# A change to a kernel

A Trainium2 kernel in raw Bass. Each change is traced through the code before it is run; then its result is given, and at the end why.

## The inputs

From the reference program:

~~~python
D_MODEL = 1024
BATCH = 1
SEQ = 512
DEPTH = 2
HEAD_DIM = 64
A_WIDTH = D_MODEL // 2
A_HEADS = A_WIDTH // HEAD_DIM
CHUNK = 128
B_WIDTH = D_MODEL // 2
CONV_WIDTH = 31
IN_WIDTH = 2 * A_WIDTH + 2 * B_WIDTH
ATTN_HEADS = D_MODEL // HEAD_DIM
DILATED_PATTERNS = ((128, 1), (512, 4), (2048, 16))
BLOCK = 128
ROPE_THETA = 10000.0
D_FF = 2816
FFN_CONV_WIDTH = 3
EPS = 1e-6
NEG = -1e30
NSA_Q_HEADS = 6
NSA_KV_HEADS = 2
NSA_HPG = NSA_Q_HEADS // NSA_KV_HEADS
NSA_WIDTH = NSA_Q_HEADS * HEAD_DIM
N_BRANCH = 3
NSA_KV_COLS = N_BRANCH * 2 * NSA_KV_HEADS * HEAD_DIM
CMP_BLOCK = 32
CMP_STRIDE = 16
CMP_HIDDEN = 64
SEL_BLOCK = 64
SEL_TOP_N = 16
WINDOW = 512
FORCE_SCORE = 1.0e4
GLA_HEADS = 6
GLA_DK = 32
GLA_DV = 64
GLA_WIDTH = GLA_HEADS * GLA_DV
GLA_GATE_RANK = 16
GLA_GATE_NORM = 16.0
GLA_CHUNK = 64
POOL_WINDOWS = (2, 4, 8, 16)
POOL_GROUPS = 4
POOL_GROUP = 64
POOL_WIDTH = POOL_GROUPS * POOL_GROUP
MIX_WIDTH = NSA_WIDTH + GLA_WIDTH + POOL_WIDTH
D_FF_2 = 4 * D_MODEL
def setup_inputs(seed=0):
    out = dict(first_inputs(seed))
    for name, value in second_inputs(seed + 1).items():
        if name != "x":
            out[name + "_2"] = value
    return out
def setup_inputs(seed=0):
    import zlib
    import numpy as np
    out = dict(_drawn_inputs(seed))
    spreads = {}
    factors = {'even_norm_g': 2.928,
     'even_b_in': 2.966,
     'even_v_ln_g': 8.0,
     'even_v_ln_b': 8.0,
     'even_b_s': 5.792,
     'even_conv_ln_g': 4.707,
     'even_conv_ln_b': 5.315,
     'odd_norm_g': 8.0,
     'ffn_norm_g': 2.909,
     'ffn_conv_b': 2.888,
     'cmp_pos_2': 22.687,
     'gla_b_gate_2': 8.0,
     'gla_norm_g_2': 23.32,
     'pool_scale_2': 22.406,
     'cmp_w1_2': 2.687}
    for name, (base, spread) in spreads.items():
        noise = np.random.default_rng([zlib.crc32(name.encode()), seed]).standard_normal(out[name].shape)
        drawn = base * np.exp(spread * noise) if base else spread * noise
        out[name] = jnp.asarray(drawn.astype(out[name].dtype))
    for name, factor in factors.items():
        out[name] = (out[name] * factor).astype(out[name].dtype)
    return out
~~~

## The kernel

This version passes the check below. Parts that the changes do not touch are left out, as marked.

~~~python
from contextlib import ExitStack
import numpy as np
import concourse.bass as bass
from concourse import mybir
F32 = mybir.dt.float32
F32R = mybir.dt.float32r
I32 = mybir.dt.int32
ALU = mybir.AluOpType
ACT = mybir.ActivationFunctionType
AX = mybir.AxisListType
P = 128
T = 512
TT = T // P
D = 1024
DC = D // P
X_PARTS = 4
HALF = D // 2
HC = HALF // P
TAPS = 31
# ... lines 20 to 32 left out
GLA_CHUNK = 64
GLA_CHUNKS = T // GLA_CHUNK
DEPTH2 = 2
# ... lines 36 to 38 left out
ALPHA = float((2 * DEPTH2) ** 0.25)
# ... lines 40 to 44 left out
RANK = 16
# ... lines 46 to 48 left out
GATE_ROW = 32
# ... lines 50 to 62 left out
OUTS = {"even": (E_OUT, 4, 4), "f0": (F_DOWN[0], 0, FC), "odd": (O_OUT, 0, PAIRS), "f1": (F_DOWN[1], 0, FC)}
for _l in range(DEPTH2):
# ... lines 65 to 80 left out
for _l in range(DEPTH2):
    VECS += [(f"gla_norm_g{_l}", 3), (f"pool_scale{_l}", 2), (f"ln1_g{_l}", DC), (f"ln1_b{_l}", DC),
             (f"ln2_g{_l}", DC), (f"ln2_b{_l}", DC)]
VEC_AT = {}
VEC_COLS = 0
for _n, _w in VECS:
    VEC_AT[_n] = VEC_COLS
    VEC_COLS += _w
VEC_EVEN = VEC_AT["odd_norm_g"]
TABLES = [("identity", P), ("ones", P), ("eps", 2), ("swap2", P), ("cumulate", P), ("head_mean", P),
          ("dilated", T), ("causal", T), ("cos", T), ("sin", T), ("cos2", T), ("sin2", T),
          ("cmp_mask", TT * N_CMP), ("inv_count", 2 * POOL_PAD),
          ("inv_window", 2), ("bias_row", 1), ("gla_mask", P)]
TAB_AT = {}
TAB_COLS = 0
for _n, _w in TABLES:
    TAB_AT[_n] = (TAB_COLS, _w)
    TAB_COLS += _w
TAB_EVEN = TAB_AT["swap2"][0]
# ... lines 100 to 105 left out
LAYER_NORMS = [f"ln{a}_{l}" for l in range(DEPTH2) for a in (1, 2)]
ADD = {n: 2 * HC + 1 + i for i, n in enumerate(LAYER_NORMS)}
ORDER = (2, 3, 4, 5, 6, 7, 0, 1)
CENT = {n: 2 * HC + DC * i for i, n in enumerate(LAYER_NORMS)}
PART = {n: 1 + i for i, n in enumerate(["f0", "odd", "f1", "final"] + LAYER_NORMS)}
NORM, _at = {}, 0
for _i, (_n, _w) in enumerate([("even", DC), ("v", HC), ("conv", HC), ("f0", DC), ("odd", DC), ("f1", DC), ("final", DC)]
# ... lines 113 to 118 stand in the diff
    _at += _w
H_FILL = {n: DC * i for i, n in enumerate(
    ["even", "even_out", "f0", "odd", "f1"] + [f"{a}{l}" for l in range(DEPTH2) for a in ("in", "out", "up")])}
XR = {n: DC * i for i, n in enumerate(
    ["f0", "odd", "f1", "final"] + [f"{a}{l}" for l in range(DEPTH2) for a in ("ln1_", "half", "ln2_")])}
def z_bank(s):
    return (s + (s >= Z_OG)) % 2
def make_tables():
    t = {}
    i = np.arange(P)
    t["identity"] = np.eye(P)
    t["ones"] = np.ones((P, P))
    t["eps"] = np.tile([EPS, LN_EPS], (P, 1))
    swap2 = np.zeros((P, P))
    half, half2 = HD // 2, 8
    for base in (0, HD):
        for d in range(half2):
            swap2[base + half2 + d, base + d] = -1.0
            swap2[base + d, base + half2 + d] = 1.0
    t["swap2"] = swap2
    pos = np.arange(T, dtype=np.float32)
    inv = (np.float32(10000.0) ** (-np.arange(half, dtype=np.float32) / np.float32(half))).astype(np.float32)
# ... lines 141 to 143 left out
    inv2 = (np.float32(500000.0) ** (-np.arange(half2, dtype=np.float32) * np.float32(2.0) / np.float32(16))).astype(np.float32)
    ang2 = (pos[None, :] * inv2[:, None]).astype(np.float32)
    cos2, sin2 = np.ones((HD, T)), np.zeros((HD, T))
# ... lines 147 to 149 left out
    same = (i[:, None] // GLA_CHUNK) == (i[None, :] // GLA_CHUNK)
    t["cumulate"] = same & (i[:, None] <= i[None, :])
    t["gla_mask"] = same & (i[:, None] <= i[None, :])
    t["head_mean"] = ((i[:, None] // HD) == (i[None, :] // HD)) / HD
    dist = P * (3 - np.arange(T)[None, :] // P) + i[:, None] - np.arange(T)[None, :] % P
# ... lines 155 to 158 left out
    token = P * np.arange(TT)[None, :, None] + i[:, None, None]
    last = CMP_STRIDE * np.arange(N_CMP)[None, None, :] + CMP_BLOCK - 1
    t["cmp_mask"] = np.where(last <= token, 0.0, BIG).reshape(P, TT * N_CMP)
    count, window = np.zeros((P, 2, POOL_PAD)), np.zeros((P, 2))
    for g, w in enumerate((2, 4, 8, 16)):
        rows = slice(HD * (g % 2), HD * (g % 2) + HD)
        count[rows, g // 2, :] = 1.0 / np.minimum(np.arange(POOL_PAD) + 1, w)
# ... lines 166 to 168 left out
    return np.concatenate([np.asarray(t[n], np.float32).reshape(P, w) for n, w in TABLES], axis=1)
def program(nc, wstream, xt, vecs, tables, spatial_w, spatial_b, gate_w, pool_w, cmp_w1, cmp_w2, cmp_p, out):
    with ExitStack() as ctx:
        def sb(name, shape, dt=F32, scope=ctx):
            return scope.enter_context(nc.sbuf_tensor(name, shape, dt))
        def sem(name):
            return ctx.enter_context(nc.semaphore(name))
        PS = ctx.enter_context(nc.psum_tensor("PS", [P, 8, T], F32))
        TAB = sb("TAB", [P, TAB_COLS])
        sb("FILL", [P, TAB_FILL])
        X = sb("X", [P, DC, T])
# ... lines 180 to 185 left out
        RSTD = sb("RSTD", [P, T])
        STD = sb("STD", [P, T])
        VEC = sb("VEC", [P, VEC_COLS])
        WARM = sb("WARM", [P, len(NORM)])
        def vec(name, j=0):
            return VEC[:, VEC_AT[name] + j:VEC_AT[name] + j + 1]
        def tab(name):
            at, w = TAB_AT[name]
            return TAB[:, at:at + w]
        with ExitStack() as even:
            NB = sb("NB", [P, DC, T], scope=even)
            CB = sb("CB", [P, HC, PAD + T], scope=even)
# ... lines 198 to 200 left out
            V = sb("V", [P, HC, T], scope=even)
# ... lines 202 to 207 left out
            RSTDV = sb("RSTDV", [P, T], scope=even)
        TAPD = Y[:].rearrange("p a b -> p (a b)")[:, 0:TAPS * P].rearrange("p (k m) -> p k m", m=P)
        with ExitStack() as ffn:
            sb("FILLF", [P, SCOPE_FILL], scope=ffn)
            NBF = sb("NBF", [P, DC, T], scope=ffn)
# ... lines 213 to 218 left out
        with ExitStack() as odd:
# ... lines 220 to 232 left out
            PB = sb("PB", [P, 2, 1280], scope=odd)
# ... lines 234 to 237 left out
        with ExitStack() as mixer:
# ... lines 239 to 264 left out
            PU = sb("PU", [P, 2, POOL_PAD + T], scope=mixer)
# ... lines 266 to 283 left out
        def keys_high(b, e, rows=slice(0, P)):
# ... lines 285 to 290 left out
        with ExitStack() as ffn2:
            sb("FILL2", [P, SCOPE_FILL], scope=ffn2)
            NB2 = sb("NB2", [P, DC, T], scope=ffn2)
# ... lines 294 to 306 left out
        y_done = sem("y_done")
        x_ready = sem("x_ready")
        h_hi = sem("h_hi")
        h_lo = sem("h_lo")
        n_sq = sem("n_sq")
        n_part = sem("n_part")
        n_sum = sem("n_sum")
# ... lines 314 to 319 stand in the diff
        e_z = sem("e_z")
        e_sig = sem("e_sig")
        e_glu = sem("e_glu")
        e_gelu = sem("e_gelu")
        e_conv = sem("e_conv")
        e_diag = sem("e_diag")
        e_conv3 = sem("e_conv3")
# ... lines 327 to 415 left out
        ROW_AT = {3: 0, 2: 512, 0: 896, 1: 1024}
# ... lines 417 to 424 left out
        def _(sp):
            def load_x(n):
                w = DC // X_PARTS
                sp.dma_start(X[:, n * w:(n + 1) * w, :], xt[:, n * w:(n + 1) * w, :]).then_inc(x_loaded[n], 16)
# ... lines 429 to 443 left out
            for n in range(DC):
                sp.wait_ge(x_new, DC * (2 * DEPTH2 - 1) + n + 1)
                sp.dma_start(out[:, n, :], X[:, n, :]).then_inc(out_stored, 16)
            sp.wait_ge(out_stored, 16 * DC)
        @block.gpsimd
        def _(pool):
# ... lines 450 to 453 left out
            def fold(dst, src, last, ready, at):
                for n in range(1, last + 1):
                    pool.wait_ge(ready, at + n + 1)
# ... lines 457 to 459 left out
                ins.then_inc(n_part, 1)
            def fold_squares(buf, nm, last=DC - 1):
                fold(buf[:, 0, :], buf, last, n_sq, NORM[nm][0])
            def fold_x(nm):
                fold(MU[:], X, DC - 2, x_ready, XR[nm])
            pool.wait_ge(r_loaded, 32)
            fold_squares(NBF, "f0")
            fold_squares(NBO, "odd")
            fold_squares(NBF, "f1")
            fold_squares(NBF, "final", DC - 2)
            for l in range(DEPTH2):
                pool.wait_ge(tile_done, L_IN[l])
                for dst, src in ((GW, gate_w), (PW, pool_w), (W2, cmp_w2), (CP, cmp_p), (W1, cmp_w1)):
                    pool.dma_start(dst[:], src[l]).then_inc(m_loaded, 16)
                pool.memset(PU[:, :, 0:POOL_PAD], 0.0)
                pool.memset(AT[:], 0.0).then_inc(m_zero, 1)
                for n in range(2):
# ... lines 477 to 479 left out
                    src, width = PU[:, n, :], 1
                    for dst in (PA, PD) if n == 0 else (PA, PD, PA, PD):
                        first = 2 * width - 1
                        pool.tensor_tensor(dst[:, first:], src[:, first:], src[:, first - width:POOL_PAD + T - width], ALU.add)
                        pool.drain()
                        src, width = dst, 2 * width
                    for half, win in ((0, PA), (1, PD)):
                        rows = slice(half * HD, (half + 1) * HD)
                        early = tab("inv_count")[rows, n * POOL_PAD:(n + 1) * POOL_PAD]
                        pool.tensor_tensor(win[rows, 0:POOL_PAD], win[rows, POOL_PAD:2 * POOL_PAD], early, ALU.mult)
                        pool.drain()
                        pool.tensor_scalar(win[rows, 2 * POOL_PAD:], win[rows, 2 * POOL_PAD:],
                                           tab("inv_window")[rows, n:n + 1], None, ALU.mult)
# ... lines 493 to 502 left out
        def _(act):
            def split_hi(i, c, first=False):
                b = c % 2
                act.wait_ge(w_loaded[b], 16 * (i + c // 2 + 1))
                if not first:
                    act.wait_ge(tile_done, 2 * i + c - 1)
                act.activation(WH[:, b, :], RAW[:, b, :], ACT.Copy).then_inc(w_hi, 1)
            def squares(buf, src, order, ready, base):
                for q, n in enumerate(order):
                    act.wait_ge(ready, base + q + 1)
                    act.activation(buf[:, n, :], src[:, n, :], ACT.Square).then_inc(n_sq, 1)
            def bring_root(nm):
                n = NORM[nm][1]
                act.activation(WARM[:, n:n + 1], tab("ones")[:, 0:1], ACT.Sqrt)
            def root(nm, bank, width):
# ... lines 518 to 524 stand in the diff
                    act.activation(HH[:, n, :], buf[:, n, :], ACT.Copy).then_inc(h_hi, 1)
            def fill_scaled(buf, gain, waits):
                for n in range(DC):
                    act.wait_ge(*waits[n])
                    high_scaled(n, gain)
                    square(buf, n)
            def high_scaled(n, gain):
                act.activation(HH[:, n, :], X[:, n, :], ACT.Identity, scale=vec(gain, n)).then_inc(h_hi, 1)
            def square(buf, n):
                act.activation(buf[:, n, :], X[:, n, :], ACT.Square).then_inc(n_sq, 1)
            def new_x(nm, n):
                act.wait_ge(x_ready, XR[nm] + n + 1)
            split_hi(0, 0, first=True)
            act.wait_ge(c_loaded, 32)
            bring_root("even")
            fill_scaled(NB, "even_norm_g", [(x_loaded[n * X_PARTS // DC], 16) for n in range(DC)])
            split_hi(0, 1, first=True)
            root("even", 2, D)
            for j in range(HC):
# ... lines 544 to 548 left out
                act.activation(SIG[:], ZE[:, 1, :], ACT.Sigmoid, bias=vec("even_b_in", 12 + j)).then_inc(e_sig, 1)
            def gelu(s):
                j = s - 2 * HC
                act.wait_ge(e_z, s + 1)
                dst = V[:, j, :] if j < HC else U[:, j - HC, :]
                act.activation(dst, ZE[:, s % 2, :], ACT.Gelu_apprx_tanh,
                               bias=vec("even_b_in", 4 + j if j < HC else j - HC)).then_inc(e_gelu, 1)
# ... lines 556 to 558 left out
            for j in range(HC):
# ... lines 560 to 562 left out
                for k in range(*DIAG_PARTS[j:j + 2]):
                    ins = act.activation(TAPD[:, k, :], tab("identity"), ACT.Identity,
                                         scale=vec("even_conv_w", (HC - 1) * TAPS + k))
                ins.then_inc(e_diag, 1)
            squares(NB, V, range(HC), n_cent, 0)
# ... lines 568 to 571 left out
            for n in range(HC):
                act.wait_ge(n_row, ROWS["v"] + n + 1)
                act.activation(V[:, n, :], NB[:, n, :], ACT.Identity, scale=vec("even_v_ln_g", n),
                               bias=vec("even_v_ln_b", n)).then_inc(e_vaff, 1)
# ... lines 576 to 584 left out
            act.activation(CONV[:, HC - 1, :], PS[:, 7, :], ACT.Identity, bias=vec("even_conv_b", HC - 1)).then_inc(e_kept3, 1)
# ... lines 586 to 593 left out
            for n in range(HC):
                if n % 2 == 0:
                    split_hi(0, E_OUT + 2 + n // 2)
                act.wait_ge(n_row, ROWS["conv"] + n + 1)
                act.activation(Y[:, HC + n, :], NB[:, n, :], ACT.Silu, scale=vec("even_conv_ln_g", n),
                               bias=vec("even_conv_ln_b", n))
# ... lines 600 to 614 left out
            def conv_ffn(l):
# ... lines 616 to 619 left out
                def last_tap(i, b, first=False):
# ... lines 621 to 624 left out
                    act.activation(ACCS[:, b, :], ZF[:, b, :], ACT.Identity, scale=w[:, 2:3], bias=w[:, 3:4]).then_inc(f_acc, 1)
# ... lines 626 to 655 left out
            def exps(u, PB=PB, NEGMAX=NEGMAX, SUM=SUM):
                for q, i in enumerate(ROW_ORDER):
                    for e in range(2):
                        w = (i + 1) * P
                        act.wait_ge(at_max, 8 * u + 2 * q + e + 1)
                        row = PB[:, e, ROW_AT[i]:ROW_AT[i] + w]
                        act.activation(row, row, ACT.Exp, scale=-1.0, bias=NEGMAX[:, 4 * e + i:4 * e + i + 1],
                                       accum_out=SUM[:, 4 * e + i:4 * e + i + 1]).then_inc(at_exp, 1)
            def keep_pt(u, PT=PT):
                for e in range(2):
                    for part, cols in enumerate((slice(0, T), slice(T, 1280))):
                        act.wait_ge(at_pt, 4 * u + 2 * e + part + 1)
                        act.activation(PT[:, e, cols], head_banks(e)[:, cols], ACT.Copy).then_inc(at_ptc, 1)
# ... lines 669 to 740 left out
            def layer_norm(nm, fill):
# ... lines 742 to 744 left out
                bias = nm.replace("_", "_b")
                for n in range(DC):
                    act.wait_ge(n_row, ROWS[nm] + n + 1)
                    if fill is not None:
                        act.activation(HH[:, n, :], NB2[:, n, :], ACT.Identity, bias=vec(bias, n)).then_inc(h_hi, 1)
                    act.activation(X[:, n, :], NB2[:, n, :], ACT.Identity, bias=vec(bias, n)).then_inc(x_new, 1)
            def mix_layer(l):
# ... lines 752 to 786 left out
                def gate_logs():
# ... lines 788 to 793 left out
                    act.activation(LS[:], LS[:], ACT.Ln, bias=1.0).then_inc(g_soft, 1)
# ... lines 795 to 808 left out
                def inverse():
                    act.wait_ge(g_q, l + 1)
                    act.activation(GA[:], BC[:], ACT.Exp, scale=-1.0).then_inc(g_inv, 1)
# ... lines 812 to 822 left out
                def cmp_exp(jj):
                    act.wait_ge(c_sm, 2 * (NSA_PAIRS * l + jj) + 2)
                    act.activation(PC[:], PC[:], ACT.Exp, scale=-1.0).then_inc(c_x, 1)
# ... lines 826 to 847 left out
                def gla_root(n):
                    act.wait_ge(g_ms, 3 * l + n + 1)
                    act.wait_ge(g_ki, l + 1)
                    act.activation(SD[n], PS[:, 4, :], ACT.Sqrt, bias=tab("eps")[:, 0:1]).then_inc(g_sd, 1)
# ... lines 852 to 978 left out
        def _(pe):
            def project(i, c, bank=None):
                b = c % 2
                bank = b if bank is None else bank
                pe.wait_ge(w_lo, 2 * i + c + 1)
                for k in range(DC):
                    w = slice(k * P, (k + 1) * P)
                    pe.matmul(PS[:, bank, :], WH[:, b, w], HH[:, k, :], start=(k == 0), stop=False)
                    pe.matmul(PS[:, bank, :], WH[:, b, w], HL[:, k, :], start=False, stop=False)
                    last = pe.matmul(PS[:, bank, :], WL[:, b, w], HH[:, k, :], start=False, stop=(k == DC - 1))
                    if k == DC - 1:
                        last.then_inc(tile_done, 1)
            def add_rows(i, c, rh, rl, first, frees=None, order=ORDER):
                b = c % 2
                pe.wait_ge(w_lo, 2 * i + c + 1)
                for n in order if first else range(DC):
                    if frees and n in frees:
                        pe.wait_ge(*frees[n])
                    w = slice(n * P, (n + 1) * P)
                    pe.matmul(PS[:, n, :], WH[:, b, w], rh, start=first, stop=False)
# ... lines 999 to 1001 left out
            def add_chunk(name, n, bank, high, low, ks=None):
                first, rows, count = OUTS[name]
                for k in range(count) if ks is None else ks:
                    slot, at = divmod(n * count + k, DC)
                    slot += first + rows
                    b, w = slot % 2, slice(at * P, (at + 1) * P)
                    pe.wait_ge(w_lo, slot + 1)
                    rh, rl = high[:, rows + k, :], low[:, rows + k, :]
                    pe.matmul(PS[:, bank, :], WH[:, b, w], rh, start=(rows + k == 0), stop=False)
                    pe.matmul(PS[:, bank, :], WH[:, b, w], rl, start=False, stop=False)
                    last = pe.matmul(PS[:, bank, :], WL[:, b, w], rh, start=False, stop=(k == count - 1))
# ... lines 1013 to 1026 left out
            def sum_rows(buf, bank, waits, done):
                for q, (n, *wait) in enumerate(waits):
                    pe.wait_ge(*wait)
                    pe.matmul(PS[:, bank, :], tab("ones"), buf[:, n, :], start=(q == 0), stop=(q == len(waits) - 1))\
                      .then_inc(done, 1)
            def sum_squares(buf, n, bank, nm, final):
                pe.wait_ge(n_sq, NORM[nm][0] + n + 1)
                last = pe.matmul(PS[:, bank, :], tab("ones"), buf[:, n, :], start=(n == 0), stop=final)
                if final:
                    last.then_inc(n_sum, 1)
            def sum_folded(buf, nm):
                pe.wait_ge(n_part, PART[nm])
                pe.matmul(PS[:, 2, :], tab("ones"), buf[:, 0, :], start=True, stop=True).then_inc(n_sum, 1)
            def sum_last(bank, folded, buf, ready, at, nm, done):
                pe.wait_ge(n_part, PART[nm])
# ... lines 1042 to 1047 stand in the diff
                for step in range(DC + behind):
                    for b in range(tiles):
                        k = step - b * behind
                        if not 0 <= k < DC:
                            continue
                        if b and k == 0:
                            pe.wait_ge(w_lo, 2 * i + 2)
                        w = slice(k * P, (k + 1) * P)
# ... lines 1056 to 1062 left out
                    if buf and step >= behind:
                        sum_squares(buf, step - behind, 2, nm, step == DC + 1)
            pe.wait_ge(c_loaded, 32)
            first_tiles(0, H_FILL["even"], 1, NB, "even")
# ... lines 1067 to 1075 left out
                        pe.wait_ge(e_diag, DIAG_PARTS.index(k) + 1)
                    last = pe.matmul(PS[:, 7, :], TAPD[:, k, :], CB[:, HC - 1, k:k + T], start=(k == 0), stop=(k == TAPS - 1))
                    if k == TAPS - 1:
                        last.then_inc(e_conv3, 1)
            for s in range(1, 12):
                tile(s)
            taps(0)
# ... lines 1083 to 1089 stand in the diff
            for t in range(TT):
                for n in range(HC):
                    pe.wait_ge(e_vaff, n + 1)
                    last = pe.transpose(PS[:, 2 + t, n * P:(n + 1) * P], V[:, n, t * P:(t + 1) * P], tab("identity"))
                last.then_inc(e_vt, 1)
            taps(2)
            tile(15)
# ... lines 1097 to 1106 left out
            for n in range(HC):
                sum_squares(NB, n, 7, "conv", n == HC - 1)
            frees = {n: (e_y, n - 1) for n in (3, 4, 5)} | {7: (n_std, NORM["conv"][1] + 1), 0: (e_z, 16)}
# ... lines 1110 to 1119 left out
            def conv_ffn(l):
                base = F_UP[l] // 2
                first_tiles(base, H_FILL[f"f{l}"], 1)
                sum_folded(NBF, f"f{l}")
# ... lines 1124 to 1128 left out
                add_chunks(f"f{l}", MH, ML, (f_mlo, FC * l), ("odd", "final")[l])
            conv_ffn(0)
            def scores(short, full, frees):
                for i in ROW_ORDER:
                    w = (i + 1) * P
                    for e in range(2):
                        bank = 2 + 3 * e + ROW_AT[i] // T
                        if i and bank in frees:
                            pe.wait_ge(*frees[bank])
                        short(head_banks(e)[:, ROW_AT[i]:ROW_AT[i] + w], e, slice(i * P, w), slice(0, w), i > 0)
                for i in ROW_ORDER:
                    w = (i + 1) * P
                    for e in range(2):
                        last = full(head_banks(e)[:, ROW_AT[i]:ROW_AT[i] + w], e, slice(i * P, w), slice(0, w), i != 2)
# ... lines 1143 to 1163 left out
            def turn_v(j):
                pe.wait_ge(o_v, j + 1)
                for t in range(TT):
                    last = pe.transpose(PS[:, 4 + 3 * (t // 2), T // 2 + (t % 2) * P:T // 2 + (t % 2 + 1) * P],
                                        VRAW[:, t * P:(t + 1) * P], tab("identity"))
                last.then_inc(o_turn, 1)
            def pair_scores(j):
                def short(out, e, qs, ks, start):
                    own = slice(e * HD, (e + 1) * HD)
# ... lines 1173 to 1210 left out
            for t in range(TT):
                last = pe.transpose(PS[:, 1, t * P:(t + 1) * P], VRAW[:, t * P:(t + 1) * P], tab("identity"))
            last.then_inc(o_turn, 1)
            turn_p(PAIRS - 1)
            pe.wait_ge(o_vt, PAIRS)
            values(PAIRS - 1, VT)
            add_chunk("odd", 1, 1, OH, OL, heads[:5])
            pe.wait_ge(o_lo, PAIRS)
            add_chunk("odd", 0, 0, OH, OL, (PAIRS - 1,))
            add_chunk("odd", 1, 1, OH, OL, range(5, PAIRS))
# ... lines 1221 to 1231 stand in the diff
                    if s == Z_OG:
                        kept(s - 1)
                    elif s == Z_OG + 1:
                        pe.wait_ge(v_kept, 2 * l + 2)
                    elif s >= 2:
                        kept(s - 2)
# ... lines 1238 to 1242 left out
                def gate_logits():
                    kept(Z_GATE)
                    for t in range(TT):
                        last = pe.transpose(PS[:, 6, t * P:(t + 1) * P], ZT[:, Z_GATE, t * P:(t + 1) * P], tab("identity"))
# ... lines 1247 to 1252 left out
                def cumulate():
                    pe.wait_ge(g_ls, l + 1)
                    for a in range(2):
                        for t in range(TT):
                            last = pe.matmul(PS[0:GK, 4 + a, t * P:(t + 1) * P], LS[:, t, a * GK:(a + 1) * GK], tab("cumulate"),
                                             start=True, stop=True)
                    last.then_inc(g_cum, 1)
                def swap(q):
# ... lines 1261 to 1263 left out
                    pe.matmul(PS[:, SWAPS[q][1], :], tab("swap2"), ZT[:, SWAPS[q][0], :], start=True, stop=True)\
                      .then_inc(r_swap, 1)
                def hidden(kv):
                    pe.wait_ge(c_tb, 2 * l + kv + 1)
                    for t in range(CMP_BLOCK):
                        for g in range(2):
                            rows = slice(g * HD, (g + 1) * HD)
# ... lines 1271 to 1273 left out
                def turn_values(b):
                    kept((Z_VS, Z_VW)[b])
                    for t in range(TT):
                        last = pe.transpose(PS[:, (3, 1)[b], t * P:(t + 1) * P], ZT[:, (Z_VS, Z_VW)[b], t * P:(t + 1) * P],
                                            tab("identity"))
# ... lines 1279 to 1354 left out
                def within(n):
# ... lines 1356 to 1359 left out
                    for t in range(TT):
                        cols = slice(t * P, (t + 1) * P)
# ... lines 1362 to 1367 left out
                def gla_values(n):
# ... lines 1369 to 1377 left out
                    for c in range(1, GLA_CHUNKS):
                        cols = slice(c * GLA_CHUNK, (c + 1) * GLA_CHUNK)
# ... lines 1380 to 1385 left out
                def gla_squares(n):
# ... lines 1387 to 1389 left out
                    pe.matmul(PS[:, 4, :], tab("head_mean"), ZT[:, SQ[n], :], start=True, stop=True).then_inc(g_ms, 1)
# ... lines 1391 to 1493 left out
            for l in range(DEPTH2):
# ... lines 1495 to 1499 left out
        def _(dve):
# ... lines 1501 to 1504 left out
            def mean(bank, width, ready, count):
                dve.wait_ge(ready, count)
                dve.tensor_scalar(MU[:], PS[:, bank, :], 1.0 / width, None, ALU.mult)
                dve.drain()
            def centre(buf, order):
                for n in order:
                    dve.tensor_tensor(buf[:, n, :], buf[:, n, :], MU[:], ALU.subtract).then_inc(n_cent, 1)
            def spread(nm, rstd=RSTD):
# ... lines 1513 to 1522 stand in the diff
            def low(buf, n, fill):
                dve.wait_ge(h_hi, fill + n + 1)
                dve.tensor_tensor(HL[:, n, :], buf[:, n, :], HH[:, n, :].bitcast(F32), ALU.subtract).then_inc(h_lo, 1)
            def low_scaled(n, gain, fill):
                dve.wait_ge(h_hi, fill + n + 1)
                dve.scalar_tensor_tensor(HL[:, n, :], X[:, n, :], vec(gain, n), HH[:, n, :].bitcast(F32), ALU.mult,
                                         ALU.subtract).then_inc(h_lo, 1)
            def add_chunk(name, n, scale=None):
                whole, count = CHUNK[name, n]
                dve.wait_ge(tile_done if whole else y_done, count)
                if scale is None:
                    ins = dve.tensor_tensor(X[:, n, :], X[:, n, :], PS[:, BANKS[name][n], :], ALU.add)
                else:
                    ins = dve.scalar_tensor_tensor(X[:, n, :], X[:, n, :], scale, PS[:, BANKS[name][n], :], ALU.mult, ALU.add)
# ... lines 1537 to 1542 left out
            spread("even")
            def normed(s):
# ... lines 1545 to 1549 left out
                dve.tensor_tensor(ZE[:, s % 2, :], PS[:, s % 2, :], RSTD[:], ALU.mult).then_inc(e_z, 1)
            def glu(j):
# ... lines 1552 to 1554 left out
                dve.scalar_tensor_tensor(CB[:, j, PAD:], ZE[:, 0, :], vec("even_b_in", 8 + j), SIG[:], ALU.add, ALU.mult)\
                   .then_inc(e_glu, 1)
            def tap(n, k, before):
                src = CB[:, n, k:k + T]
                w = vec("even_conv_w", n * TAPS + k)
                if k == 0:
                    ins = dve.tensor_scalar(CONV[:, n, :], src, w, vec("even_conv_b", n), ALU.mult, ALU.add)
                else:
                    dve.wait_ge(e_conv, before)
                    ins = dve.scalar_tensor_tensor(CONV[:, n, :], src, w, CONV[:, n, :], ALU.mult, ALU.add)
                ins.then_inc(e_conv, 1)
            def two_chunks(first, last):
                for k in range(first, last):
                    for n in range(2):
                        tap(n, k, 2 * k + n - 1)
            def third_chunk(first, last):
                for k in range(first, last):
# ... lines 1572 to 1575 left out
            def mix_y(n):
                dve.wait_ge(e_mix, n + 1)
                dve.tensor_tensor(MIX[:, n % 2, :].rearrange("p (a b) -> p a b", a=TT),
                                  PS[:, 2 + n, :].rearrange("p (a b) -> p a b", a=TT),
                                  BS[:, n:n + 1, :].to_broadcast([P, TT, P]), ALU.add)
                dve.drain()
                dve.wait_ge(e_gelu, HC + n + 1)
                dve.tensor_tensor(Y[:, n, :], MIX[:, n % 2, :], U[:, n, :], ALU.mult).then_inc(e_y, 1)
# ... lines 1584 to 1587 left out
                    glu(s // 2)
                taps = (0, 0, 0, 0, 3, 2, 2, 2, 2, 3, 2, 3)[s]
                two_chunks(done, done + taps)
                done += taps
            two_chunks(done, done + 6)
            mean(2, HALF, n_add, HC)
            centre(V, range(HC))
# ... lines 1595 to 1603 stand in the diff
            third_chunk(0, 22)
            step(15)
            third_chunk(22, TAPS)
            dve.wait_ge(s_loaded, 32)
            mean(6, HALF, n_add, 2 * HC)
            centre(CONV, range(HC))
            mix_y(0)
# ... lines 1611 to 1617 left out
            spread("conv", RSTDV)
            for n in range(HC):
                dve.tensor_tensor(NB[:, n, :], CONV[:, n, :], RSTDV[:], ALU.mult).then_inc(n_row, 1)
# ... lines 1621 to 1634 left out
            def conv_ffn(l):
# ... lines 1636 to 1638 left out
                spread(f"f{l}")
                def normed(i, b, first=False):
                    if not first:
                        dve.wait_ge(f_conv, 2 * FC * l + 2 * i + b - 1)
                    dve.wait_ge(tile_done, 2 * (base + i) + b + 1)
                    dve.tensor_tensor(ZF[:, b, :], PS[:, b, :], RSTD[:], ALU.mult).then_inc(f_z, 1)
                def taps(i, b):
                    w = VEC[:, bass.ds(VEC_AT[cv] + 8 * i + 4 * b, 4)]
                    dve.wait_ge(f_acc, 2 * FC * l + 2 * i + b + 1)
                    for back in (1, 2):
                        acc = ACCS[:, b, back:T]
                        ins = dve.scalar_tensor_tensor(acc, ZF[:, b, 0:T - back], w[:, 2 - back:3 - back], acc, ALU.mult, ALU.add)
# ... lines 1651 to 1653 left out
                def gated(i, first=False):
                    if not first:
# ... lines 1656 to 1658 left out
                    dve.tensor_tensor(MID[:], SG[:], ACCS[:, 1, :], ALU.mult).then_inc(f_mid, 1)
# ... lines 1660 to 1689 left out
            def maxima(u, mask, PB=PB, NEGMAX=NEGMAX, SUM=SUM):
                for q, i in enumerate(ROW_ORDER):
                    for e in range(2):
                        w = (i + 1) * P
                        row = slice(ROW_AT[i], ROW_AT[i] + w)
# ... lines 1695 to 1699 left out
            def divide(u, gates=None, PB=PB, SUM=SUM, RCP=RCP):
                for e in range(2):
# ... lines 1702 to 1707 left out
                    for i in range(TT):
                        row = PB[:, e, ROW_AT[i]:ROW_AT[i] + (i + 1) * P]
# ... lines 1710 to 1712 left out
            def rope(dst, side, j, c):
                dve.wait_ge(o_raw, 2 * j + side + 1)
                dve.tensor_tensor(dst, PS[:, c % 2, :], COSR, ALU.mult).then_inc(o_cos, 1)
# ... lines 1716 to 1718 left out
            def low_q(j):
                dve.wait_ge(o_high, 2 * j + 2)
                for e in range(2):
                    own, other = slice(e * HD, (e + 1) * HD), slice((1 - e) * HD, (2 - e) * HD)
                    ins = dve.scalar_tensor_tensor(QS[other, e, :], QR[own, :], -SCORE_SCALE, QS[own, e, :].bitcast(F32),
                                                   ALU.mult, ALU.subtract)
                ins.then_inc(o_low, 1)
            def low_k(j):
                dve.wait_ge(o_high, 2 * j + 1)
                for e in range(2):
                    own = slice(e * HD, (e + 1) * HD)
                    ins = dve.tensor_tensor(KL[own, :], KR[own, :], KS[own, e, :].bitcast(F32), ALU.subtract)
                ins.then_inc(o_low, 1)
            def normed_v(m, c, b):
                dve.wait_ge(tile_done, O_QKV + 6 * m + c + 1)
                dve.tensor_tensor(VRAW[:], PS[:, b, :], RSTD[:], ALU.mult).then_inc(o_v, 1)
# ... lines 1735 to 1740 left out
            spread("odd")
            dve.tensor_tensor(COSR, tab("cos"), RSTD[:], ALU.mult)
            dve.tensor_tensor(SINR, tab("sin"), RSTD[:], ALU.mult)
# ... lines 1744 to 1774 left out
            divide(PAIRS - 1)
            heads_low(PAIRS - 1)
            for n in range(DC):
                if n:
                    split_lo(0, O_OUT + n + 1)
                add_chunk("odd", n)
# ... lines 1781 to 1787 stand in the diff
                for n in range(DC):
# ... lines 1789 to 1799 stand in the diff
                        dve.scalar_tensor_tensor(HL[:, n - 1, :], NB2[:, n - 1, :], vec(bias, n - 1), HH[:, n - 1, :].bitcast(F32),
                                                 ALU.add, ALU.subtract).then_inc(h_lo, 1)
            def mix_layer(l):
                z0 = L_IN[l]
                def lo(s):
                    split_lo(0, z0 + s)
                def kept(s):
# ... lines 1807 to 1813 left out
                def from_end():
                    dve.wait_ge(g_grow, l + 1)
                    for a in range(2):
                        bc = chunked(BC[:])[:, a]
                        ends = bc[:, :, GLA_CHUNK - 1:GLA_CHUNK].to_broadcast([GK, GLA_CHUNKS, GLA_CHUNK])
                        ins = dve.tensor_tensor(chunked(GB[:])[:, a], ends, bc, ALU.subtract)
                    ins.then_inc(g_diff, 1)
                def decay_queries():
                    kept(Z_GQ + 1)
                    q = ZT[0:GK, Z_GQ:Z_GQ + 2, :]
                    dve.scalar_tensor_tensor(q, q, GLA_DK ** -0.5, GA[:], ALU.mult, ALU.mult).then_inc(g_q, 1)
                def decay_keys():
                    kept(Z_GK + 1)
                    dve.wait_ge(g_end, l + 1)
                    dve.tensor_tensor(GB[:], ZT[0:GK, Z_GK:Z_GK + 2, :], GB[:], ALU.mult).then_inc(g_ke, 1)
                def inverse_keys():
                    dve.wait_ge(g_inv, l + 1)
                    k = ZT[0:GK, Z_GK:Z_GK + 2, :]
                    dve.tensor_tensor(k, k, GA[:], ALU.mult).then_inc(g_ki, 1)
                def turn(q):
                    dve.wait_ge(r_swap, 6 * l + q + 1)
                    z = ZT[:, SWAPS[q][0], :]
                    dve.tensor_tensor(z, z, tab("cos2"), ALU.mult)
                    dve.tensor_tensor(MU[:], PS[:, SWAPS[q][1], :], tab("sin2"), ALU.mult)
# ... lines 1838 to 1840 left out
                def low_queries(jj):
                    dve.wait_ge(k_high, 5 * l + 2 + jj)
                    for e in range(2):
                        own, other = slice(e * HD, (e + 1) * HD), slice((1 - e) * HD, (2 - e) * HD)
# ... lines 1845 to 1847 left out
                def low_keys(b):
                    dve.wait_ge(k_own, 2 * l + b + 1)
                    for e in range(2):
                        own = slice(e * HD, (e + 1) * HD)
# ... lines 1852 to 1883 left out
                def cmp_divide(jj):
# ... lines 1885 to 1897 left out
                    dve.tensor_tensor(PC[:], PC[:], share, ALU.mult).then_inc(c_p, 1)
# ... lines 1899 to 1950 left out
                def gla_gate(n):
                    dve.wait_ge(g_sil, l + 1)
                    o = ZT[:, Z_GV + n, :]
                    dve.tensor_tensor(o, o, ZT[:, Z_OG + n, :], ALU.mult).then_inc(g_y, 1)
# ... lines 1955 to 2037 left out
            def square_ffn(l):
                for half in range(2):
                    up = L_IN[l] + Z_TILES + DC + half * 2 * F2H
                    done = F2C * l + F2H * half
                    with dve.Fori(0, F2H // 2) as i:
                        for b in range(2):
                            dve.wait_ge(q_relu, done + 2 * i + b + 1)
                            dve.tensor_tensor(SB[:, b, :], RB[:, b, :], RB[:, b, :], ALU.mult).then_inc(q_sq, 1)
# ... lines 2046 to 2074 left out
def lay_out(a):
# ... lines 2076 to 2081 left out
        both = np.stack([up[:, :FF].reshape(D, FC, P), up[:, FF:].reshape(D, FC, P)], 2).reshape(D, 2 * FF)
# ... lines 2083 to 2087 left out
    for l in range(DEPTH2):
        w = a["w_in_2"][l]
        at = np.cumsum([0, 384, 768, 18, 192, 192, 384, 16, 384, 256])
        q, kv, gates, gq, gk, gv, rank, og, pu = (w[:, at[n]:at[n + 1]] for n in range(9))
        none = np.zeros((D, P), np.float32)
        first = np.concatenate([rank, none[:, :GATE_ROW - RANK], gates, none[:, :P - GATE_ROW - gates.shape[1]]], 1)
# ... lines 2094 to 2097 left out
        cols = np.concatenate([first, kv[:, 0], kv[:, 1], pu, *threes, gv, kv[:, 2], kv[:, 3], *head, kv[:, 4], kv[:, 5], og], 1)
# ... lines 2099 to 2152 left out
~~~

## The check

Each version is built for the chip and then run in the instruction-level simulator with its race detector on. The run must end, and the outputs must be finite and agree with the reference within bounds. A version can fail by a data race, a semaphore race, a deadlock, NaN or inf, wrong values, a read of memory that it has not written, or a refusal by the build. The simulator fills memory that was never written with NaN and refuses most reads of bytes that still belong to an earlier tile.

## Change 1, to the kernel above

~~~diff
--- before.py
+++ after.py
@@ -113,6 +113,8 @@
                               + [(f"ln{a}_{l}", DC) for l in range(DEPTH2) for a in (1, 2)]):
     NORM[_n] = (_at, _i)
     _at += _w
+WIDE = {n: i + 1 for i, n in enumerate(["v", "final"] + [f"ln{a}_{l}" for l in range(DEPTH2) for a in (1, 2)])}
+QUARTER = 32
 ROWS, _at = {}, 0
 for _n, _w in [("v", HC), ("conv", HC), ("final", DC)] + [(f"ln{a}_{l}", DC) for l in range(DEPTH2) for a in (1, 2)]:
     ROWS[_n] = _at
@@ -314,6 +316,8 @@
         n_add = sem("n_add")
         n_cent = sem("n_cent")
         n_std = sem("n_std")
+        n_inv = sem("n_inv")
+        n_wide = sem("n_wide")
         n_row = sem("n_row")
         e_pad = sem("e_pad")
         e_mask = sem("e_mask")
@@ -518,7 +522,8 @@
                 n = NORM[nm][1]
                 eps = tab("eps")[:, 1:2] if nm.startswith("ln") else tab("eps")[:, 0:1]
                 act.wait_ge(n_sum, n + 1)
-                act.activation(STD[:], PS[:, bank, :], ACT.Sqrt, scale=1.0 / width, bias=eps).then_inc(n_std, 1)
+                cols = slice(0, P if nm in WIDE else T)
+                act.activation(STD[:, cols], PS[:, bank, cols], ACT.Sqrt, scale=1.0 / width, bias=eps).then_inc(n_std, 1)
             def rows_hi(buf, base):
                 for n in range(DC):
                     act.wait_ge(n_row, base + n + 1)
@@ -1042,6 +1047,19 @@
                 pe.matmul(PS[:, bank, :], tab("ones"), folded, start=True, stop=False)
                 pe.wait_ge(ready, at + DC)
                 pe.matmul(PS[:, bank, :], tab("ones"), buf[:, DC - 1, :], start=False, stop=True).then_inc(done, 1)
+            def sum_quarters(src, bank, ready, first, final):
+                pe.wait_ge(*ready)
+                for q in range(TT):
+                    last = pe.matmul(PS[q * QUARTER:(q + 1) * QUARTER, bank, 0:P], tab("ones")[:, 0:QUARTER],
+                                     src[:, q * P:(q + 1) * P], start=first, stop=final)
+                if final:
+                    last.then_inc(n_sum, 1)
+            def widen(nm, bank):
+                pe.wait_ge(n_inv, WIDE[nm])
+                for q in range(TT):
+                    row = slice(q * QUARTER, q * QUARTER + 1)
+                    last = pe.matmul(PS[:, bank, q * P:(q + 1) * P], tab("ones")[row, :], STD[row, P:2 * P], start=True, stop=True)
+                last.then_inc(n_wide, 1)
             def first_tiles(i, fill, tiles, buf=None, nm=None):
                 pe.wait_ge(w_lo, 2 * i + 1)
                 behind = DC // 2 if tiles == 2 else 2 if buf else 0
@@ -1083,7 +1101,8 @@
             sum_rows(V, 2, [(n, e_gelu, n + 1) for n in range(HC)], n_add)
             tile(12)
             for n in range(HC):
-                sum_squares(NB, n, 3, "v", n == HC - 1)
+                sum_quarters(NB[:, n, :], 3, (n_sq, NORM["v"][0] + n + 1), n == 0, n == HC - 1)
+            widen("v", 4)
             tile(13)
             taps(1)
             tile(14)
@@ -1221,11 +1240,14 @@
             for n, bank in zip(range(2, DC), (4, 5, 6, 7, 3, 2)):
                 add_chunk("odd", n, bank, OH, OL)
             conv_ffn(1)
-            sum_last(2, NBF[:, 0, :], NBF, n_sq, NORM["final"][0], "final", n_sum)
+            sum_quarters(NBF[:, 0, :], 2, (n_part, PART["final"]), True, False)
+            sum_quarters(NBF[:, DC - 1, :], 2, (n_sq, NORM["final"][0] + DC), False, True)
+            widen("final", 3)
             def layer_norm(nm):
                 sum_last(0, MU[:], X, x_ready, XR[nm], nm, n_add)
                 for n in range(DC):
-                    sum_squares(NB2, n, 3, nm, n == DC - 1)
+                    sum_quarters(NB2[:, n, :], 3, (n_sq, NORM[nm][0] + n + 1), n == 0, n == DC - 1)
+                widen(nm, 2)
             def mix_layer(l):
                 z0 = L_IN[l]
                 def tile(s):
@@ -1513,10 +1535,14 @@
                 dve.wait_ge(n_std, NORM[nm][1] + 1)
                 dve.reciprocal(rstd[:], STD[:])
                 dve.drain()
+            def spread_wide(nm):
+                dve.wait_ge(n_std, NORM[nm][1] + 1)
+                dve.reciprocal(STD[:, P:2 * P], STD[:, 0:P]).then_inc(n_inv, 1)
+                dve.wait_ge(n_wide, WIDE[nm])
             def rows(buf, src, gain, fill):
                 for n in range(DC + 1):
                     if n < DC:
-                        dve.scalar_tensor_tensor(buf[:, n, :], src[:, n, :], vec(gain, n), RSTD[:], ALU.mult, ALU.mult)\
+                        dve.scalar_tensor_tensor(buf[:, n, :], src[:, n, :], vec(gain, n), PS[:, 3, :], ALU.mult, ALU.mult)\
                            .then_inc(n_row, 1)
                     if n:
                         low(buf, n - 1, fill)
@@ -1595,9 +1621,9 @@
             two_chunks(done + 6, done + 7)
             step(12)
             two_chunks(done + 7, done + 9)
-            spread("v", RSTDV)
+            spread_wide("v")
             for n in range(HC):
-                dve.tensor_tensor(NB[:, n, :], V[:, n, :], RSTDV[:], ALU.mult).then_inc(n_row, 1)
+                dve.tensor_tensor(NB[:, n, :], V[:, n, :], PS[:, 4, :], ALU.mult).then_inc(n_row, 1)
             step(13)
             two_chunks(done + 9, TAPS)
             step(14)
@@ -1781,7 +1807,7 @@
                 low_scaled(n, "ffn_norm_g1", H_FILL["f1"])
             conv_ffn(1)
             split_lo(0, L_IN[0] + 1)
-            spread("final")
+            spread_wide("final")
             rows(X, X, "final_norm_g", H_FILL["in0"])
             def layer_norm(nm, fill, slot=None):
                 dve.wait_ge(n_add, ADD[nm])
@@ -1789,11 +1815,11 @@
                     dve.scalar_tensor_tensor(X[:, n, :], PS[:, 0, :], -1.0 / D, X[:, n, :], ALU.mult, ALU.add).then_inc(n_cent, 1)
                 if slot:
                     split_lo(0, slot)
-                spread(nm)
+                spread_wide(nm)
                 gain, bias = nm.replace("_", "_g"), nm.replace("_", "_b")
                 for n in range(DC + 1):
                     if n < DC:
-                        dve.scalar_tensor_tensor(NB2[:, n, :], X[:, n, :], vec(gain, n), RSTD[:], ALU.mult, ALU.mult)\
+                        dve.scalar_tensor_tensor(NB2[:, n, :], X[:, n, :], vec(gain, n), PS[:, 2, :], ALU.mult, ALU.mult)\
                            .then_inc(n_row, 1)
                     if n and fill is not None:
                         dve.wait_ge(h_hi, fill + n)
~~~

### Trace

1. The diff, hunk by hunk.
- Constants: `WIDE` = v 1, final 2, ln1_0 3, ln2_0 4, ln1_1 5, ln2_1 6; `QUARTER` = 32.
- New semaphores `n_inv`, `n_wide`.
- ACT `root`: for names in `WIDE`, reads PS[:, bank, 0:128] and writes STD[:, 0:128].
- PE `sum_quarters`: four matmuls into PS partitions 32q..32q+31, columns 0:128. PE `widen`: four matmuls, operands on partition 32q, output PS[:, bank, 128q:128q+128]; waits `n_inv`, increments `n_wide`.
- PE "v": quarters into bank 3, `widen("v", 4)` before `tile(13)`.
- PE "final": quarters into bank 2, widen into bank 3. `layer_norm`: quarters into bank 3, widen into bank 2.
- DVE `spread_wide`: reciprocal STD[:, 0:128] to STD[:, 128:256]. `rows` reads bank 3 in place of RSTD.
- DVE "v": reads bank 4 in place of RSTDV.
- DVE "final": `spread_wide`.
- DVE `layer_norm`: `spread_wide`, reads bank 2.

2. Values and flags of `sum_quarters`. The lhsT `ones[:, 0:32]` is [128, 32] and the rhs is [128, 128], so the output is [32, 128] at partitions 0, 32, 64, 96. Quadrant q holds the sums for tokens 128q..128q+127. For "v": n=0 issues four `start=True` matmuls, n=1 and n=2 add, n=3 adds with stop. Does a later start clear an earlier group's bits? The Trainium skill, "PSUM — Partial Sum Buffer", states that the zero region is the bank times the quadrants written, and that groups in different quadrants are independent. Each group owns one quadrant, so the sums survive. All four share row tile 0 and differ in column tile, on disjoint partitions. `root` reads columns 0:128 on 128 partitions, all written.

3. Semaphore counts. `n_sum` gets one increment per norm, at `final`, as before. "final" keeps both waits of `sum_last`: `(n_part, PART["final"])` and `(n_sq, NORM["final"][0] + DC)`. `n_inv` and `n_wide` each rise once per wide norm in program order v, final, ln1_0, ln2_0, ln1_1, ln2_1, which gives 1..6 and equals `WIDE`. Each increment has a single producer and sits on an engine instruction.

4. STD. ACT writes 0:128 and increments `n_std`; DVE waits `n_std`, writes 128:256, increments `n_inv`; PE waits `n_inv` before reading STD[32q, 128:256]. The reciprocal's source and destination are disjoint. Can the next `root` overwrite STD while `widen` reads it? That root waits `n_sum`, incremented by a later PE matmul, and matmuls complete in program order. The order holds through that wait. The `drain` of `spread` is gone, and its role is taken by `dve.wait_ge(n_wide, ...)`, which follows the reciprocal's completion through PE.

5. Is there a cycle around `widen("v", 4)`? PE now stops before `tile(13)` until `n_inv` ≥ 1. DVE reaches `spread_wide("v")` after `step(12)` and `two_chunks`; `step(13)` comes after the NB rows. `step(12)` needs tile 12, which PE issues before the sums. The ACT lines 568 to 571 around `root("v")` are left out; the old `spread("v")` already waited on `n_std` before `step(13)`. The printed lines form no cycle.

6. The four matmuls of `widen`, by hand, for "v":
- q=0: lhsT `ones[0:1, :]`, rhs `STD[0:1, 128:256]`, out PS[:, 4, 0:128].
- q=1: operands on partition 32, out PS[:, 4, 128:256].
- q=2: partition 64, out PS[:, 4, 256:384].
- q=3: partition 96, out PS[:, 4, 384:512].
Contraction is 1, operands are fp32 in SBUF, start partitions are 0/32/64/96, both operands start on the same partition. The values are right: 1/std of each token spread over 128 partitions. `start=True` clears bits only, and nothing accumulates, so earlier columns keep their data.

7. Are those four writes ordered? The Trainium skill, "TensorE: Matmul & The Clock Gate", states that the row tile follows the operands' start partition and that small-K matmuls in distinct row groups run concurrently, a few nanoseconds apart. Here q=0..3 are row tiles 0, 32, 64, 96. All four write bank 4, each on all 128 partitions, so on the same bank and the same quadrants. The PSUM page of the Trainium skill states that different row tiles may not access one bank at the same time, that software must synchronise them, and that such writes raise the collision error even though queue order is kept. In the loop only `last.then_inc(n_wide, 1)` carries an increment; there is no wait or drain between q=0 and q=1. Program order of start and end does not stop the overlap. Disjoint columns do not help either, since the rule goes by bank and quadrant. This is an unordered bank conflict, in the first `widen`, on every schedule. The same holds for bank 3 at "final" and bank 2 in each layer norm.

8. Bank 4 at "v" against other users. The next writer is the transpose loop `PS[:, 2 + t, ...]`, t=2, after `pe.wait_ge(e_vaff, n + 1)`. At t=0 PE waits for n=0..3, so `e_vaff` ≥ 4, which needs `n_row` ≥ `ROWS["v"]` + 4, the last DVE read of bank 4. That chain closes it. No printed line uses bank 4 earlier in this layer.

9. Bank 3 at "final". `widen` follows `n_inv`, late on DVE, after the `add_chunk` reads of the f1 phase in DVE order; `BANKS` is left out. After `rows`, which reads bank 3 eight times, PE's next writes start with tiles gated by the H fill, which hangs on `n_row`; later users of bank 3 in `mix_layer` are in lines left out. The DVE instruction has one PSUM tensor input, which is legal.

10. Bank 2 in `layer_norm`. DVE reads it for n=0..7 and increments `n_row`. With `fill` set, PE's next tiles wait on the fill. With `fill` None the following PE lines are left out, so no finding is drawn. ACT reads bank 3 in `root` before `n_inv`, apart from bank 2.

11. Weighing. Counts, values, the STD hand-off and bank 4's later reuse close on printed lines. The fault that stands is step 7: four row-tile matmuls into one bank with nothing between them, certain and met at `widen("v", 4)`, before any of the unseen places of steps 9 and 10. A build refusal of an operand at partition 96 is not supported by any printed rule. The forecast is a PSUM bank conflict reported as a data race.

Verdict before the run: it fails with a data race (chance of passing: 17 in 100).

### Result

The version failed with a data race.

~~~text
PsumBankConflict: PSUM bank conflict (core 0): PE WRITE(PS) and the earlier PE WRITE(PS) both use PSUM bank 4, partitions 0-31, and nothing orders them: the earlier instruction is PE instruction #351 and engine PE is only synchronized with PE instructions through #350. PSUM collision: two Tensor Engine matmuls from different row tiles (stationary operands at SBUF partitions 0 and 32, tiling mode 32x128) write the same PSUM bank quadrant (partitions 0-127 and 0-127) without ordering. The PE array runs different row tiles of one tiling mode concurrently; on trn2 this is NRT error 1004 (PSUM_COLLISION) at 4 or more fp32 columns per matmul and silently wrong sums at 1-2 columns.
Prior Instruction I-3082 :  PE Matmult wait:S[n_inv]>=1 out=[dt.float32@PS_set+2048:[[4096, 128], [1, 128]]] in=[dt.float32@STD_set+128:[[512, 1], [1, 128]], dt.float32@TAB_set+128:[[4001, 1], [1, 128]]] start_tensor_calc=True stop_tensor_calc=True tile_size=(32, 128) tile_position=(0, 0) 
Current Instruction I-3083 :  PE Matmult out=[dt.float32@PS_set+2176:[[4096, 128], [1, 128]]] in=[dt.float32@STD_set+16512:[[512, 1], [1, 128]], dt.float32@TAB_set+128160:[[4001, 1], [1, 128]]] start_tensor_calc=True stop_tensor_calc=True tile_size=(32, 128) tile_position=(32, 0) 
~~~

## Trying a fix

Step 7 found this. In `widen("v", 4)`, instruction #351 is q=0 with operands at partition 0; the current instruction is q=1, at partition 32. Both write bank 4 in tiling mode 32x128. PE is synchronized only through #350, so the four matmuls need completion waits between them.

~~~diff
--- before.py
+++ after.py
@@ -1059,6 +1059,8 @@
                 for q in range(TT):
                     row = slice(q * QUARTER, q * QUARTER + 1)
-                    last = pe.matmul(PS[:, bank, q * P:(q + 1) * P], tab("ones")[row, :], STD[row, P:2 * P], start=True, stop=True)
-                last.then_inc(n_wide, 1)
+                    if q:
+                        pe.wait_ge(n_wide, TT * (WIDE[nm] - 1) + q)
+                    pe.matmul(PS[:, bank, q * P:(q + 1) * P], tab("ones")[row, :], STD[row, P:2 * P], start=True, stop=True)\
+                      .then_inc(n_wide, 1)
             def first_tiles(i, fill, tiles, buf=None, nm=None):
                 pe.wait_ge(w_lo, 2 * i + 1)
@@ -1539,5 +1541,5 @@
                 dve.wait_ge(n_std, NORM[nm][1] + 1)
                 dve.reciprocal(STD[:, P:2 * P], STD[:, 0:P]).then_inc(n_inv, 1)
-                dve.wait_ge(n_wide, WIDE[nm])
+                dve.wait_ge(n_wide, TT * WIDE[nm])
             def rows(buf, src, gain, fill):
                 for n in range(DC + 1):
~~~

Each row tile now starts after its predecessor completes, in all six uses of `widen`. Counts end at 4, 8, up to 24; PE waits for 4(W-1)+q and DVE for 4W, so neither waits on a later matmul. The next norm's increments follow its `n_inv` wait, after the DVE wait. The remaining risk is a hidden user of bank 3 at "final" or bank 2 in `layer_norm`; the printed chains there look closed. Chance of passing: 86 in 100.

The patched version passed the check.

The run confirms that, in the simulator, the waits in `widen` order the four row tiles and that the new counts end without a deadlock; the patched version was not run on a chip. It is a cure: each matmul completes before the next row tile writes the bank. It gives up the overlap of those four matmuls. The forecast's "the printed chains there look closed" goes too far: `BANKS` and later PE lines are left out.

## Why change 1 failed

The deciding rule is the one that step 7 takes from the PSUM page: different row tiles of one tiling mode may not write one bank quadrant unless software orders them, even on disjoint columns. Before the change every matmul of these norms contracted over all 128 partitions, as those of `sum_quarters` still do, in one row tile where queue order suffices, and the reciprocal was taken over all 512 columns on VectorE, with no `widen`.

A chip would be harmed: that page reports error 1004 at 4 or more fp32 columns, and each matmul writes 128 (not run on a chip).

The trace in hindsight. The forecast before the first run was right, by the right cause. Step 7 decided it. One remark in step 9 is false: it says that the later users of bank 3 in `mix_layer` are in lines left out, but the printed `turn_values` writes `PS[:, (3, 1)[b], t * P:(t + 1) * P]`, which is bank 3 for b = 0, after `kept((Z_VS, Z_VW)[b])`. This did not touch the verdict.

Steps 5, 9 and 10 rested partly on left-out lines (ACT around `root("v")`, `BANKS`, later users of banks 3 and 2); step 8's remark on earlier use of bank 4 covers the printed lines only. The patched version keeps those banks and adds waits only inside `widen`, between its own matmuls; it passed, so the simulator found no second fault there. Step 11's doubt on a build refusal at partition 96 is settled: the failing version was built and ran, and the patched version keeps those operands and passed.

To carry over. When a change slices matmul operands to start at partitions 32, 64 or 96, check whether matmuls from different row tiles of one tiling mode write the same PSUM bank and quadrant with no completion wait or explicit drain between them; queue order and disjoint columns do not separate them.
